# A change to a kernel

A Trainium2 kernel in Tile. Each change is traced through the code before it is run; then its result is given, and at the end why.

## The inputs

From the reference program:

~~~python
D_MODEL = 1024
BATCH = 1
SEQ = 128
DEPTH = 2
DEC_BATCH = 1
DEC_SEQ = 1024
PAST_LEN = 256
GRID_W = 64
N_EVEN = (DEPTH + 1) // 2
N_ODD = DEPTH // 2
DA_HEADS = 4
DA_QK = 64
DA_V = 2 * DA_QK
DA_WIDTH = DA_HEADS * DA_V
S5_WIDTH = D_MODEL - DA_WIDTH
S5_CH = 16
S5_GROUPS = S5_WIDTH // S5_CH
S5_STATE = 64
IN_WIDTH = 3 * DA_WIDTH + S5_WIDTH
POOL_WINDOWS = (2, 4, 8, 16)
POOL_GROUPS = len(POOL_WINDOWS)
POOL_CH = D_MODEL // POOL_GROUPS
FF_HIDDEN = 4 * D_MODEL
N_MOD = 6
ROPE_BASE = 10000.0
Q_BLOCK = 128
EPS = 1e-6
kernel_name = 'hybrid_diffattn_s5_pool_diffusion_step'
~~~

The reference program's inputs, by name, type and shape:

~~~text
x_prompt: float32 [1, 128, 1024]
x_sample: float32 [1, 1024, 1024]
cache_k: float32 [1, 1, 256, 4, 128]
cache_v: float32 [1, 1, 256, 4, 128]
state_s5: float32 [1, 1, 2, 32, 64, 2]
c: float32 [1, 1024]
c_ctx: float32 [1024]
mod_w: float32 [2, 1024, 6144]
mod_b: float32 [2, 6144]
norm_g: float32 [2, 2, 1024]
mix_w_in: float32 [1, 1024, 2048]
mix_w_out: float32 [1, 1024, 1024]
diff_lambda_qk: float32 [1, 4, 64]
diff_subln_g: float32 [1, 128]
s5_lambda_re: float32 [1, 2, 32, 64]
s5_lambda_im: float32 [1, 2, 32, 64]
s5_log_dt: float32 [1, 2, 32]
s5_b_re: float32 [1, 2, 32, 64, 16]
s5_b_im: float32 [1, 2, 32, 64, 16]
s5_c_re: float32 [1, 2, 32, 16, 64]
s5_c_im: float32 [1, 2, 32, 16, 64]
s5_d: float32 [1, 512]
s5_w_glu: float32 [1, 512, 512]
pool_w: float32 [1, 4, 256, 256]
pool_scale: float32 [1, 1024]
ff_w1: float32 [2, 1024, 4096]
ff_w2: float32 [2, 4096, 1024]
final_norm_g: float32 [1024]
~~~

## The kernel

This version passes the check below. Parts that the changes do not touch are left out, as marked.

~~~python
import math
import numpy as np
import concourse.bass as bass
import concourse.tile as tile
from concourse import mybir
from concourse.masks import make_identity
F32 = mybir.dt.float32
F32R = mybir.dt.float32r
I32 = mybir.dt.int32
AF = mybir.ActivationFunctionType
ALU = mybir.AluOpType
AX = mybir.AxisListType
PSUM = bass.MemoryType.PSUM
DRAM = bass.MemoryType.DRAM
D = 1024
KT = 8
TL, TX = 1024, 128
NTOK = TL + TX
NB = 3
BN = 384
BX = BN + 2
HEADS = 4
PAST = 256
KEYS = TL + PAST
G = 32
C8 = 8
NCL, NCX = TL // C8, TX // C8
CX0 = NCL + 2
UC = CX0 + NCX
NPS = 3 * G + 256 + 2 * KT
SLOTS = UC + 1
BBN = 512 + 4 * UC
FF = 4096
NFF = FF // 128
EPS = 1e-6
RB = 3
CV = 5
SC = lambda n: (0, 0) if n < 4 else (2, 2)
PIN = "TPVSA"
PINA = "T"
L0 = (3,)
MI = 4
CMB = "A"
SO = 1
FP = (range(8), range(8), ())
TS = 4
T0 = 1
TABV = (0,)
SH1 = 3
YV = (0,)
GF = (True, True)
SQV = ()
SQP = ()
LS = 4
NS = 22
KH = (0, 3)
KN = {5: 0, 32: 3}
NP = 2
NQ = 0
MODT = (0, 1, 2, 3, 4, 5, 10, 11)
MODV = ((24, 40),)
TB = 3
MB = 2
LAM_INIT = 0.8 - 0.6 * math.exp(-0.3 * 0)
WINDOWS = (2, 4, 8, 16)
MAGIC = 12582912.0
SEGS = [[(0, BN, 0)], [(0, BN, 0)], [(0, 256, 0), (256, BN, 1)]]
def build(nc, tc, a, o, probe=None):
    pinned = set()
    class Engine:
        def __init__(self, name, e):
            self.name, self.e = name, e
        def __getattr__(self, op):
            f = getattr(self.e, op)
            def call(*args, **kw):
                ins = f(*args, **kw)
                if self.name in pinned:
                    tc.keep_in_program_order(ins)
                return ins
            return call
    V, A, T, P, S_ = (Engine(n, e) for n, e in (("V", nc.vector), ("A", nc.scalar), ("T", nc.tensor),
                                                ("P", nc.gpsimd), ("S", nc.sync)))
    dma = S_.dma_start
    dma2 = nc.scalar.dma_start
    def pr(name, ap):
        if probe is not None:
            probe(nc, name, ap)
    class Pool:
        def __init__(self, name, side=None, space=None, waits="tile"):
            kw = dict(name=name, bufs=1)
            if waits is not None:
                kw["reuse_waits"] = waits
            if space is not None:
                kw["space"] = space
            if side is not None:
                kw["side"] = side
            self.cm = tc.tile_pool(**kw)
            self.p = self.cm.__enter__()
        def __call__(self, shape, dt, name, bufs=1, tag=None):
            return self.p.tile(shape, dt, name=name, tag=tag or name, bufs=bufs)
        def close(self):
            self.cm.__exit__(None, None, None)
    def tt(e, out, x, y, op):
        return e.tensor_tensor(out, x, y, op=op)
    def stt(e, out, x, s, y, op0, op1):
        e.scalar_tensor_tensor(out, x, s, y, op0=op0, op1=op1)
# ... lines 107 to 109 left out
    qS = dr([HEADS, 2, 2, 2, 32, NTOK], F32, "qS")
    kS = dr([HEADS, 2, 2, 2, 32, KEYS + TX], F32, "kS")
    vS = dr([HEADS, 128, 11, 128], F32, "vS")
    oS = dr([2, G, 128, 128], F32, "oS")
    mS = dr([G, C8, 16, 128], F32, "mS")
    cS = dr([KT, 128, NTOK], F32, "cS")
    K = Pool("consts", side="left")
# ... lines 117 to 127 left out
    def part(n, pat=None, **kw):
        v = pk_[0][:, off[0]:off[0] + n]
        off[0] += n
        return v.rearrange(pat, **kw) if pat else v
# ... lines 132 to 144 left out
    W = Pool("W", side="left")
    turns = [0]
    def raw_tile(shape, dt=F32):
        turns[0] = (turns[0] + 1) % 3
        return W(shape, dt, "raw", bufs=2) if turns[0] else W(shape, dt, "raw1")
    WA = [Pool("WA", side="left")]
    WB = [2]
    GB = [2]
    YB = [3]
    H = Pool("H", side="left")
    UR = Pool("u", side="left")
    ar8, ai8, ar16, ai16 = (UR([128, 2, G], F32, nm) for nm in ("ar8", "ai8", "ar16", "ai16"))
    def u_tile():
        return UR([128, C8, UC], F32, "U", bufs=4)
    pmm = Pool("pmm", side="left", space=PSUM)
    psn = Pool("psn", side="left", space=PSUM)
    def bcast(ap, shape):
        return ap.to_broadcast(shape)
    def table_set(name):
        return nc.scalar.preload_act_table_set(name)
    table_set("silu_and_others")
    IT = Pool("inT", side="right")
    inT = IT([128, G, 2, 128], F32, "inT")
    S = Pool("s5p", side="right")
# ... lines 169 to 179 left out
    def mod_steps(layer, n, rawp=None, resp=None):
        gp = lambda shape, nm: psn(shape, F32, nm, bufs=GB[0], tag="g")
        pm = []
        raws = {}
        def load(k2):
            raws[k2] = (rawp or (lambda: raw_tile([128, 2, 512])))()
            dma(raws[k2], a["mod_w"][MODT.index(n), k2])
        def quarter(k2):
            if k2 == 0:
                pm.append(gp([128, 512], "pm"))
            if k2 not in raws:
                load(k2)
            raw = raws[k2]
            for j in range(2):
                k = 2 * k2 + j
                g = k % 4
                T.matmul(pm[0][32 * g:32 * g + 32], csil[:, k], raw[:, j], start=k < 4, stop=k >= 4,
                         tile_position=(0, 32 * g))
            if k2 == 3:
                pm.append(ms_tile())
                last_ms[0] = A.activation(pm[1], pm[0], AF.Copy)
        def result():
            ms = pm[1]
            p2 = resp() if resp else gp([128, 4, 2], "p2")
            for j in range(4):
                last_p2[0] = T.matmul(p2[:, j], ms[:, 128 * j:128 * j + 128], sel2, start=True, stop=True)
            tt(V, modc[layer][:, 4 * n:4 * n + 4], p2,
               modb[:, layer, 4 * n:4 * n + 4, None].to_broadcast([128, 4, 2]), ALU.add)
        return [lambda k2=k2: quarter(k2) for k2 in range(4)] + [result, load]
    def mod_chunk(layer, n, rawp=None):
        for f in mod_steps(layer, n, rawp)[:5]:
            f()
    def scale_vec(i):
        layer, half = divmod(i, 2)
        s = modc[layer][:, (3 * half + 1) * 8:(3 * half + 2) * 8]
        stt(V, avec[i], s, 1.0, ng[:, i, :, None].to_broadcast([128, KT, 2]), ALU.add, ALU.mult)
    last_bc = [None]
    last_p2 = [None]
    last_ms = [None]
    def norm_sums(xb, sq, s4, done=False):
        ps = psn([128, BN], F32, "nps", bufs=GB[0], tag="g")
        for k in range(KT):
            if not done:
                A.activation(sq(k), xb[k], AF.Square)
            g = k % 4
            T.matmul(ps[32 * g:32 * g + 32], ones32, sq(k, True), start=k < 4, stop=k >= 4, tile_position=(0, 32 * g))
        A.activation(s4, ps, AF.Copy)
        pb = psn([128, BN], F32, "npb", bufs=GB[0], tag="g")
        last_bc[0] = T.matmul(pb, selbc, s4, start=True, stop=True)
        return pb
    def norm_root(pb, y, u):
        A.activation(y, pb, AF.Ln, bias=epsc)
        A.activation(y, y, AF.Exp, scale=-0.5)
        tt(V, u, y, y, ALU.mult)
        stt(V, u, pb, epsc, u, ALU.add, ALU.mult)
        V.tensor_scalar(u, u, -0.5, 1.5, op0=ALU.mult, op1=ALU.add)
        tt(V, y, y, u, ALU.mult)
        return y
    def sq_tile(more=False):
        last = []
        def sq(k, again=False):
            if not again:
                last[:] = [hid([128, BN], F32, ("ph", "pl")[k % 2]) if more else HP([128, BN], F32, "r", bufs=2)]
            return last[0]
        return sq
    def norm_stats(xb, more=False):
        pb = norm_sums(xb, sq_tile(more), HP([128, BN], F32, "s", bufs=2))
        return norm_root(pb, HP([128, BN], F32, "y", bufs=YB[0]), HP([128, BN], F32, "s", bufs=2))
    def gains(i, b, k0, xs, hi, lo):
        for k, (x_, h_, l_) in enumerate(zip(xs, hi, lo), k0):
            for s0, s1, r in SEGS[b]:
                g, xk = avec[i][:, k, r:r + 1], x_[:, s0:s1]
                act = A.activation(h_[:, s0:s1], xk, AF.Copy, scale=g)
                stt(V, l_[:, s0:s1], xk, g, h_[:, s0:s1], ALU.mult, ALU.subtract)
        return act
    def shift_columns(s, hi, lo):
        A.activation(hi[:, :, BN:BX], s, AF.Copy)
        tt(V, lo[:, :, BN:BX], s, hi[:, :, BN:BX], ALU.subtract)
    parts = lambda t: [t[:, k] for k in range(t.shape[1])]
    def weights(src, shape, scale=None, nm="w", nb=None, pool=None):
        return split(load_raw(src, shape), shape, scale, nm, nb, pool)
    def load_raw(src, shape):
        raw = raw_tile(shape)
        dma(raw, src)
        return raw
    def split(raw, shape, scale=None, nm="w", nb=None, pool=None):
        pool, nb = pool or WA[0], nb or WB[0]
        hi = pool(shape, F32R, nm + "h", bufs=nb)
        lo = pool(shape, F32R, nm + "l", bufs=nb)
        if scale is None:
            A.activation(hi, raw, AF.Copy)
            tt(V, lo, raw, hi, ALU.subtract)
        else:
            A.activation(hi, raw, AF.Copy, scale=scale)
            stt(V, lo, raw, scale, hi, ALU.mult, ALU.subtract)
        return hi, lo
    def mm3(p, w, x, nk, order=None):
        n = 0
        for k in order or range(nk):
            for wi, xi in ((0, 0), (0, 1), (1, 0)):
                last = T.matmul(p, w[wi][:, k], x[xi][k], start=n == 0, stop=n == 3 * nk - 1)
                n += 1
        return last
# ... lines 283 to 286 left out
    def rawx():
        nraw[0] += 1
        if nraw[0] % (RB + MB) < MB:
            t = S([128, C8, UC], F32, "mraw", tag="usm", bufs=2)
            return t.rearrange("p s c -> p (s c)")[:, :1024].rearrange("p (j n) -> p j n", j=2)
        return raw_tile([128, 2, 512])
    def load_x(b, q):
        for i in range(4 * b, 4 * b + 4):
            q(xh[i][:, :, :BN], a["x"][b][:, 2 * (i % 4):2 * (i % 4) + 2])
    scratch = lambda: u_tile().rearrange("p s c -> p (s c)")[:, :BN]
    sqs = {}
    def squares_x(b, ks):
        if b not in sqs:
            sqs[b] = H([128, KT, BX if b else BN], F32, f"sq{b}", tag=f"hi{min(b + 1, 2)}")[:, :, :BN]
        for k in ks:
            if (b, k) in SQV:
                tt(V, sqs[b][:, k], xs[b][k], xs[b][k], ALU.mult)
            elif (b, k) in SQP:
                tt(P, sqs[b][:, k], xs[b][k], xs[b][k], ALU.mult)
            else:
                A.activation(sqs[b][:, k], xs[b][k], AF.Square)
    def sums(b):
        return norm_sums(xs[b], lambda k, again=False: sqs[b][:, k], scratch(), True)
    def root(b, pb):
        ys.append(norm_root(pb, H([128, BN], F32, f"y{b}"), scratch()))
    def split_x(b):
        hi, lo = H([128, KT, BX if b == 2 else BN], F32R, f"hi{b}"), []
        if b == 0:
            squares_x(b, range(2 * LS))
        for n in range(4 * b, 4 * b + 4):
            k = 2 * (n % 4)
            if b == 0 and k + 2 * LS < KT:
                squares_x(b, (k + 2 * LS, k + 2 * LS + 1))
            l_ = H([128, 2, BX if b == 2 else BN], F32R, f"lo{n}", tag=f"x{n - 1 if n else 12}")
            act = gains(0, b, k, xs[b][k:k + 2], parts(hi[:, k:k + 2]), parts(l_))
            if b == 2:
                shift_columns(modc[0][:, k:k + 2], hi[:, k:k + 2], l_)
            lo.extend(parts(l_))
        hb.append((parts(hi), lo))
        return act
    res = lambda: psA([128, 4, 128], F32, "pt", bufs=2)[:, :, :2]
# ... lines 328 to 350 left out
        V.tensor_scalar(k, t, 1.4426950408889634, MAGIC, op0=ALU.mult, op1=ALU.add)
# ... lines 352 to 355 left out
        V.tensor_scalar(p, r, cf[7], None, op0=ALU.mult)
        for i in (6, 5, 4, 3, 2, 1):
            stt(V, p, p, cf[i], r, ALU.add, ALU.mult)
        V.tensor_scalar(p, p, 1.0, None, op0=ALU.add)
        V.tensor_scalar(k, k, 127.0 + 8388608.0, None, op0=ALU.add)
        V.tensor_scalar(k.bitcast(I32), k.bitcast(I32), 23, None, op0=ALU.logical_shift_left)
# ... lines 362 to 370 left out
    dt_ = ex1[:, :G]
    tt(V, lamn, ex1[:, G + 1:G + 2], ex1[:, G:G + 1], ALU.subtract)
    V.tensor_scalar(lamn, lamn, -LAM_INIT, None, op0=ALU.add)
    lre, lim = prm[:, 0], prm[:, 1]
# ... lines 375 to 384 left out
    V.tensor_scalar(kk, kk, MAGIC, None, op0=ALU.add)
    V.tensor_scalar(kk, kk, -MAGIC, None, op0=ALU.add)
    arg = S([128, 2, G], F32, "arg")
    angb = ang[:, None, :].to_broadcast([128, 2, G])
    c1 = 6.28125
    c2 = float(np.float32(2 * math.pi - c1))
    c3 = 2 * math.pi - c1 - c2
    stt(V, arg, kk, -c1, angb, ALU.mult, ALU.add)
    stt(V, arg, kk, -c2, arg, ALU.mult, ALU.add)
    stt(V, arg, kk, -c3, arg, ALU.mult, ALU.add)
# ... lines 395 to 401 left out
    tt(V, pw[:, :, 1], trig, mag[:, None, :].to_broadcast([128, 2, G]), ALU.mult)
    def cmul(e, ore, oim, xr, xi, yr, yi, tmp, neg_im=False):
        tt(e, ore, xr, yr, ALU.mult)
        tt(e, tmp, xi, yi, ALU.mult)
        tt(e, ore, ore, tmp, ALU.subtract)
        tt(e, oim, xr, yi, ALU.mult)
        tt(e, tmp, xi, yr, ALU.mult)
        tt(e, oim, oim, tmp, ALU.add)
# ... lines 410 to 420 left out
    tt(V, ai16, ai8, ai8, ALU.mult)
    tt(V, ar16, ar16, ai16, ALU.subtract)
    stt(V, ai16, ar8, 2.0, ai8, ALU.mult, ALU.mult)
    fden = S([128, 3, G], F32, "fden")
# ... lines 425 to 436 left out
    tt(V, fden[:, 2], am1, lim, ALU.mult)
    tt(V, ff[:, 1], ff[:, 1], fden[:, 2], ALU.subtract)
    tt(V, ff, ff, fden[:, 0:1].to_broadcast([128, 2, G]), ALU.mult)
    bb = UR([128, BBN], F32, "bb")[:, :2 * (G + 1) * 16].rearrange("p (r g h) -> p r g h", r=2, h=16)
# ... lines 441 to 468 left out
    def table(src, pwr, g0, n, x, tmp):
        sh = [128, n, C8, 16]
        q = lambda j: pwr[:, j, :, g0:g0 + n].rearrange("p s g -> p g s")[:, :, :, None].to_broadcast(sh)
        w = lambda j: src[j][:, g0:g0 + n, None, :].to_broadcast(sh)
        return x[:, 0], x[:, 1], tmp.rearrange("p (g s h) -> p g s h", g=n, s=C8), q, w
# ... lines 474 to 486 left out
    def project(w, b):
        p = pmm([128, BX], F32, "pmm", bufs=4)
        last = mm3(p[:, :BX if b == 2 else BN], w, hb[b], KT)
        if b == 2:
            cf = K([128, 2], F32, "pcf", bufs=2)
            A.activation(cf, p[:, BN:BX], AF.Copy)
            return p[:, :BN], last, cf
        return p[:, :BN], last
    U = [u_tile() for i in range(4)]
    when = iter(((0, 1), (2,), (3,), (4, 5), (6,), (7,)))
    for pair in range(2):
        us_ = []
        for i in range(2 * pair, 2 * pair + 2):
            if i >= 2:
                wu.append(weights(a["w_in"][i], [128, KT, 128]))
            usm = S([128, C8, UC], F32, "usm", bufs=2)
            V.memset(usm[:, :, NCL:CX0], 0.0)
            us_.append(usm)
        for b in range(NB):
            for i in range(2 * pair, 2 * pair + 2):
                usm = us_[i % 2]
                p, lastu, *cf = project(wu[i], b)
                for s0, s1, q in SEGS[b]:
                    c0 = 48 * b + s0 // C8 + 2 * q
                    ud = usm[:, :, c0:c0 + (s1 - s0) // C8].rearrange("p s c -> p c s")
                    tt(V, ud, p[:, s0:s1].rearrange("p (c s) -> p c s", s=C8),
                       ys[b][:, s0:s1].rearrange("p (c s) -> p c s", s=C8), ALU.mult)
                if b == 2:
                    for c0, c1, q in ((0, NCL, 0), (CX0, UC, 1)):
                        A.activation(usm[:, :, c0:c1], usm[:, :, c0:c1], AF.Identity, bias=cf[0][:, q:q + 1])
                    dma2(uS[128 * i:128 * i + 128], usm)
                    us = uS[128 * i:128 * i + 128].rearrange("(g h) s c -> s h g c", h=16)
# ... lines 519 to 524 left out
    R = Pool("mix", side="left")
    ST = R([128, G, 2, SLOTS], F32, "ST").rearrange("p g r s -> p r g s")
    def carry(e, g0, n, m, t1, t2):
        k = UC // 2
        cur, nxt = ST[:, :, g0:g0 + n, 2 - m:2 - m + 2 * k - 1:2], ST[:, :, g0:g0 + n, 3 - m:3 - m + 2 * k - 1:2]
        sh = [128, 2, n, k]
        tt(e, t1, cur, ar8[:, :, g0:g0 + n, None].to_broadcast(sh), ALU.mult)
        tt(e, t2, cur[:, ::-1], ai8[:, :, g0:g0 + n, None].to_broadcast(sh), ALU.mult)
        tt(e, t1, t1, t2, ALU.add)
        tt(e, nxt, nxt, t1, ALU.add)
    wq = {}
    def proj_load(i):
        if i < 12:
            wq[i] = W([128, KT, 128], F32, "raw1")
            dma(wq[i], a["w_in"][4 + i])
    def proj_split(i):
        if i < 12:
            wq[i] = split(wq[i], [128, KT, 128], scale=0.125 if i % 3 == 0 else None)
# ... lines 543 to 545 left out
    pin_ = Pool("pin", side="right", space=PSUM)
    cvv = W([128, 2, 2, 3, UC // 2], F32, "cvv", tag="raw", bufs=2)
    cvp = H([128, 2, 2, 1, UC // 2], F32, "cvp", tag="x11")
    ms_tile = lambda: H([128, 512], F32, "ms", tag="x11")
    for gi, g0 in enumerate(range(0, G, 3)):
        n = min(3, G - g0)
        for ri in range(2):
            p = pin_([128, 3, UC], F32, "pin", bufs=2)
            for j in range(n):
                g = g0 + j
                T.matmul(p[:, j], inT[:, g, ri], U[g // 8][:, g % 8], start=True, stop=True)
            s = ST[:, ri, g0:g0 + n]
            A.activation(s[0:64, :, 1:UC + 1], p[0:64, :n], AF.Copy)
# ... lines 559 to 568 left out
    RP = Pool("rope", side="right")
# ... lines 570 to 573 left out
    A.activation(ncim, ncim, AF.Copy, scale=-1.0)
    def s5_table(i):
# ... lines 576 to 578 left out
        def products():
            e = V if i in TABV else P
            tt(e, xr, q(0), w(0), ALU.mult)
            tt(e, tmp, q(1), w(1), ALU.mult)
            tt(e, xr, xr, tmp, ALU.add)
            tt(e, xi, q(0), w(1), ALU.mult)
            tt(e, tmp, q(1), w(0), ALU.mult)
            tt(e, xi, xi, tmp, ALU.subtract)
        def windows():
            for r, x in enumerate((xr, xi)):
                dma(oS[r, g0:g0 + 2].rearrange("g p m -> p g m"), x.rearrange("p g s h -> p g (s h)"))
            pk = psn([128, 512], F32, "pk", bufs=GB[0], tag="g")
            for reg in range(3):
                for ri in range(2):
                    for gi in range(2):
# ... lines 594 to 596 left out
                        co = 32 * gi + (64 if reg == 0 else 0)
                        ro = slice(co, co + 32)
                        if reg == 0:
                            o_, l_, r_, rp = pk[ro, 0:112], bw[64:128], x[64:128, 16:128], 64
# ... lines 601 to 612 left out
        return products, windows
    cos = RP([128, NTOK], F32, "cos")
    sin = RP([128, NTOK], F32, "sin")
    dma(cos, a["cos"])
    dma(sin, a["sin"])
    rp = lambda shape, dt, name: RP(shape, dt, name, bufs=3, tag="rp")
    def scan_step(j):
        sh = [128, 2, G]
# ... lines 621 to 625 left out
        else:
            cur, nxt, ar, ai = ST[:, :, :, 2 * j], ST[:, :, :, 2 * j + 2], ar16, ai16
        t1 = RP(sh, F32, "sc1")
        t2 = RP(sh, F32, "sc2")
        tt(V, t1, cur, ar, ALU.mult)
        tt(V, t2, cur[:, ::-1], ai, ALU.mult)
# ... lines 632 to 638 left out
    def finish(f):
        if late[0]:
            late[0]()
        late[0] = f
    def keys_in(h):
        kk_ = H([128, 2, PAST], F32R, "chl", tag="x11") if h in KH else rp([128, 2, PAST], F32R, "chl")
        raw = kk_.bitcast(F32)[:, 1]
        dma(raw, a["cache_k"][h])
        def last():
            A.activation(kk_[:, 0], raw, AF.Copy)
            tt(V, kk_[:, 1], raw, kk_[:, 0], ALU.subtract)
            dma(kS[h].rearrange("i x m r c -> (x m r) i c")[:, :, TL:KEYS], kk_.bitcast(F32))
        finish(last)
    step = [0]
    def scan(n):
        for _ in range(n):
            if step[0] < NCL // 2:
                scan_step(step[0])
                step[0] += 1
    def unscaled(b, p, cf, z):
        tt(V, z, p, ys[b], ALU.mult)
        scan(SC(n)[0])
        for s0, s1, q in SEGS[b]:
            A.activation(z[:, s0:s1], z[:, s0:s1], AF.Identity, bias=cf[:, q:q + 1])
    def qk_block(h, kind, b, p, cf, mid):
# ... lines 664 to 674 left out
        def last():
# ... lines 676 to 678 left out
                hl = rp([128, 2, BN], F32R, "zz")
            A.activation(hl[:, 0], z, AF.Copy)
            tt(V, hl[:, 1], z, hl[:, 0], ALU.subtract)
            x = hl.bitcast(F32)
            if kind == 0:
                dma(qS[h].rearrange("i x m r c -> (x m r) i c")[:, :, b * BN:(b + 1) * BN], x)
                return
            kd = kS[h].rearrange("i x m r c -> (x m r) i c")
            if b < 2:
                dma(kd[:, :, b * BN:(b + 1) * BN], x)
            else:
                dma(kd[:, :, 768:1024], x[:, :, 0:256])
                dma(kd[:, :, KEYS:KEYS + TX], x[:, :, 256:384])
        finish(last)
    def v_block(h, b, p, cf, mid):
        zz = rp([128, 2, BN], F32, "vz")
        z, vv = zz[:, 0], zz[:, 1].rearrange("p (t e) -> p t e", t=3)
        unscaled(b, p, cf, z)
        mid()
        scan(SC(n)[1])
        def last():
            if b == 2:
                dma(o["nv"][h], z[:, 256:384])
            pt = pvt([128, 3, 128], F32, "pvt", bufs=1)
            for j in range(3):
                T.transpose(pt[:, j], z[:, 128 * j:128 * j + 128], ident)
            A.activation(vv, pt, AF.Copy)
            if b < 2:
                dma(vS[h][:, 3 * b:3 * b + 3], vv)
            else:
                dma(vS[h][:, 6:8], vv[:, 0:2])
                dma(vS[h][:, 10:11], vv[:, 2:3])
        finish(last)
    def out_tiles(oc):
        if oc % 2 == 0:
            m = UR([128, BBN], F32, "mE", tag="bb")
            ori = S3([128, 2, 4, 128], F32, "ori", tag="craw")
            return (ori[:, 0], ori[:, 1]), m[:, :512].rearrange("p (g x) -> p g x", g=4), (
                UR([128, 2, 2, UC], F32, "E", tag="pout"), m[:, 512:].rearrange("p (r g c) -> p r g c", r=2, g=2))
        ori = [S3([128, 4, 128], F32, nm, tag="in_ri", bufs=2) for nm in ("orr", "oii")]
        return ori, S3([128, 4, 128], F32, "mt"), [W([128, 2, 2, UC], F32, "E", tag="raw", bufs=2) for _ in range(2)]
    def out_load(oc, ori, mt):
        g0 = 4 * oc
        for r, x in enumerate(ori):
            dma(x, oS[r, g0:g0 + 4].rearrange("g p m -> p g m"))
        dma(mt, mS[g0:g0 + 4].rearrange("g s h x -> (s h) g x"))
    def out_states(oc, g2, E):
        gg = 4 * oc + 2 * g2
        A.activation(E[0:64], ST[0:64, :, gg:gg + 2, 0:UC], AF.Copy)
        A.activation(E[64:128, :, :, 0:NCL], ST[64:128, :, gg:gg + 2, 0:NCL][:, :, :, ::-1], AF.Copy)
        A.activation(E[64:128, :, :, CX0:UC], ST[64:128, :, gg:gg + 2, CX0:UC][:, :, :, ::-1], AF.Copy)
        V.memset(E[64:128, :, :, NCL:CX0], 0.0)
    def out_products(oc, ori, mt, E):
        orr, oii = ori
        g0 = 4 * oc
        for g2 in range(2):
            p = psn([128, 2, UC], F32, "py", bufs=GB[0], tag="g")
            for j in range(2):
                gi = 2 * g2 + j
                g = g0 + gi
                T.matmul(p[:, j], orr[:, gi], E[g2][:, 0, j], start=True, stop=False)
                T.matmul(p[:, j], oii[:, gi], E[g2][:, 1, j], start=False, stop=False)
                T.matmul(p[:, j], mt[:, gi], U[g // 8][:, g % 8], start=False, stop=True)
            yb = S3([128, 2, UC], F32, "yb", tag=("in_t", "kt")[g2])
            A.activation(yb, p, AF.Copy)
            dma(yS[g0 + 2 * g2:g0 + 2 * g2 + 2].rearrange("g p c -> p g c"), yb)
    hd = {}
    def load_head(h):
        Q = [HB([128, NTOK], F32R, f"Q{m}", bufs=2) for m in range(2)]
        Kd = [HB([128, KEYS + TX], F32R, f"Kd{m}", bufs=2) for m in range(2)]
        Kl = HB([128, KEYS + TX], F32R, "Kl", bufs=2)
        Vv = HB([128, 11, 128], F32, "Vv", bufs=2)
        l1 = HB([128, 9], F32, "l1", bufs=2)
        hd[h] = (Q, Kd, Kl, Vv, l1)
        cast = P.dma_start
        cast(Q[0], qS[h, :, :, 0])
        for half in range(2):
            cast(Kd[0][64 * half:64 * half + 64], kS[h, 0, :, 0])
        yield
        cast(Kl[0:64], kS[h, 1, :, 0])
        cast(Q[1][0:64], qS[h, 1, :, 1])
        yield
        cast(Q[1][64:128], qS[h, 0, :, 1])
        cast(Kd[1][0:64], kS[h, 0, :, 1])
        yield
        cast(Kd[1][64:128], kS[h, 0, :, 1])
        cast(Kl[64:128], kS[h, 1, :, 1])
        yield
        dma(Vv[:, 0:8], vS[h][:, 0:8])
        dma(Vv[:, 10:11], vS[h][:, 10:11])
        dma(Vv[:, 8:10], a["cache_v"][h].rearrange("p (t e) -> p t e", t=2))
    mods, tabs, outs = {}, {}, {}
    tab_at = lambda m: T0 + 5 * m // TS
    mraw = lambda: W([128, 2, 512], F32, "raw", bufs=2)
    def mod_load(j):
        i, j = divmod(j, 4)
        if i < 4:
            if j == 0:
                mods[i] = mod_steps(0, MODT[4 + i], mraw)
            mods[i][5](j)
    def before(n):
        i, k = divmod(n - 3 * MI, 3)
        if 0 <= i < 4:
            for j in ((0,), (1,), (2, 3))[k]:
                mods[i][j]()
                mod_load(4 * i + j + 2)
        if k == 1 and 1 <= i < 5:
            mods[i - 1][4]()
        for m in range(G // 2):
            if tab_at(m + 2) == n:
                tabs[m][1]()
        oc = n - NS - 2
        if 0 <= oc < 8:
            out_products(oc, *outs.pop(oc))
    def after(n):
        i, k = divmod(n, 3)
        for m in range(G // 2):
            if tab_at(m) == n:
                tabs[m] = s5_table(m)
                tabs[m][0]()
        oc = n - NS
        if 0 <= oc < 8:
            assert step[0] >= NCL // 2
            ori, mt, E = outs[oc] = out_tiles(oc)
            out_load(oc, ori, mt)
    def post(n):
        oc = n + 1 - NS
        if 0 <= oc < 8:
            assert step[0] >= NCL // 2
            for g2 in range(2):
                carry(V, 4 * oc + 2 * g2, 2, 2, *(RP([128, 2, 2, UC // 2], F32, nm) for nm in ("sc1", "sc2")))
        oc = n - NS
        if 0 <= oc < 8:
            for g2 in range(2):
                out_states(oc, g2, outs[oc][2][g2])
    mod_load(0)
    mod_load(1)
    n, loads = 0, None
    for i in range(12):
        h, kind = divmod(i, 3)
        if i == 1:
            pinned.update(PIN)
        proj_load(i + 1)
        w, cf = wq.pop(i), None
        for b in (2, 0, 1):
            p, last, *c = project(w, b)
            cf = c[0] if c else cf
            before(n)
            if n in KN:
                keys_in(KN[n])
            (qk_block if kind < 2 else v_block)(h, *((kind,) if kind < 2 else ()), b, p, cf, lambda: after(n))
            post(n)
            if b == 2:
                proj_split(i + 1)
            if n == NS + 9:
                S3.close()
                R.close()
                UR.close()
                HB = Pool("heads", side="right")
                loads = load_head(0)
            if loads:
                next(loads, None)
            n += 1
        if kind == 1 and h not in KH:
            keys_in(h)
        if step[0] == NCL // 2:
            step[0] += 1
            sfin = RP([128, 2, G], F32, "sfin")
            V.tensor_copy(sfin, ST[:, :, :, UC])
            dma(o["ns"], sfin)
    finish(None)
    for _ in loads:
        pass
    pinned.clear()
    tc_ln0.__exit__(None, None, None)
    pvt.close()
    psn.close()
    pmm.close()
    H.close()
    WA[0].close()
    BA = Pool("blkA", side="left")
    ga = [BA([128, KT, BX], F32R, "blk", bufs=3) for _ in range(NB)]
    AT = Pool("att", side="right")
    pS = Pool("pS", side="left", space=PSUM)
    ofs = {}
    last_set = [None]
    SP = [pS([128, KEYS], F32, f"SP{m}") for m in range(2)]
    pT = Pool("pT", side="right", space=PSUM)
    work = [(h, qb) for h in range(HEADS) for qb in range(9)]
    st = {}
    cur = {}
    def scores(i, m):
        h, qb = work[i]
        Q, Kd, Kl, Vv, l1 = hd[h]
        q0 = 128 * qb
        if m == 0:
            cur[i] = (AT([128, 2], F32, "nm", bufs=2), AT([128, 2], F32, "ll", bufs=2), [])
        nm, ll, ee = cur[i]
        if qb < 8:
            cuts, n, k0 = ((0, 512), (512, 1024), (1024, KEYS)), KEYS, 0
        else:
            cuts, n, k0 = ((0, TX),), TX, KEYS
        pr_ = slice(64 * m, 64 * m + 64)
        for c0, c1 in cuts:
            T.matmul(SP[m][:, c0:c1], Q[m][:, q0:q0 + 128], Kd[m][:, k0 + c0:k0 + c1], start=True, stop=False)
            T.matmul(SP[m][:, c0:c1], Q[m][pr_, q0:q0 + 128], Kl[pr_, k0 + c0:k0 + c1], start=False, stop=True)
    def top(i, m):
        n = KEYS if work[i][1] < 8 else TX
        V.tensor_reduce(cur[i][0][:, m:m + 1], SP[m][:, 0:n], AX.X, ALU.max, negate=True)
    def exps(i, m):
        nm, ll, ee = cur[i]
        n = KEYS if work[i][1] < 8 else TX
        e = AT([128, KEYS], F32, f"e{m}", bufs=4 - 2 * m)
        last_set[0] = A.activation(e[:, :n], SP[m][:, 0:n], AF.Exp, bias=nm[:, m:m + 1], accum_out=ll[:, m:m + 1])
        ee.append(e[:, :n])
    def ratio(i):
        h, qb = work[i]
        ll = cur[i][1]
        cf = AT([128, 1], F32, "cf", bufs=2)
        V.reciprocal(cf, ll[:, 1:2])
        V.tensor_scalar(cf, cf, ll[:, 0:1], lamn, op0=ALU.mult, op1=ALU.mult)
        V.tensor_copy(hd[h][4][:, qb:qb + 1], ll[:, 0:1])
        cur[i] = (cf, cur[i][2])
    def combine(i):
        cf, ee = cur.pop(i)
        A.activation(ee[1], ee[1], AF.Identity, scale=cf)
        tt(P, ee[0], ee[0], ee[1], ALU.add)
        st[i] = ee[0]
    wt = {}
    def turn(i, k0):
        if k0 == 0:
            wt[i] = AT([128, 10, 128], F32, "wt", bufs=2)
        n = 4 if work[i][1] < 8 else 1 - k0 // 4
        if n == 0:
            return
        pt = pT([128, 4, 128], F32, "tp", bufs=2)
        for j in range(n):
            T.transpose(pt[:, j], st[i][:, 128 * (k0 + j):128 * (k0 + j + 1)], ident)
        if k0 == 4:
            V.tensor_copy(wt[i][:, k0:k0 + n], pt[:, :n])
        else:
            A.activation(wt[i][:, k0:k0 + n], pt[:, :n], AF.Copy)
    def values(t, i):
        po = pT([128, 4, 128], F32, "tp", bufs=2)
        two = t < nw and work[t][1] < 8
        if two:
            for j in range(2):
                T.transpose(po[:, j], st[t][:, 128 * (8 + j):128 * (9 + j)], ident)
        if i >= 0:
            h, qb = work[i]
            Vv = hd[h][3]
            nk = 10 if qb < 8 else 1
            for k in range(nk):
                T.matmul(po[:, 2], wt[i][:, k], Vv[:, k if qb < 8 else 10], start=k == 0, stop=k == nk - 1)
        def copies():
            if two:
                A.activation(wt[t][:, 8:10], po[:, 0:2], AF.Copy)
            if i >= 0:
                if h not in ofs:
                    ofs[h] = RP([128, 9, 128], F32, "of", tag=("cos", "sin")[h % 2]), AT([128, 4, 9], F32, "vv", bufs=2)
                A.activation(ofs[h][0][:, qb], po[:, 2], AF.Copy)
        def squares():
            if i >= 0:
                of, vv = ofs[h]
                V.scalar_tensor_tensor(AT([128, 128], F32, "sq"), of[:, qb], 1.0, of[:, qb], op0=ALU.mult,
                                       op1=ALU.mult, accum_out=vv[:, 3, qb:qb + 1])
        return copies, squares
    def head_norm(h):
        l1, (of, vv) = hd[h][4], ofs[h]
        v, y, u, ss = (vv[:, j] for j in range(4))
        stt(V, v, l1, EPS * 128.0, l1, ALU.mult, ALU.mult)
        tt(V, v, v, ss, ALU.add)
        V.tensor_scalar(v, v, 1.0 / 128.0, None, op0=ALU.mult)
        V.tensor_scalar(y.bitcast(I32), v.bitcast(I32), 1, None, op0=ALU.logical_shift_right)
        V.tensor_scalar(y.bitcast(I32), y.bitcast(I32), -1.0, float(0x5F3759DF), op0=ALU.mult, op1=ALU.add)
        for n in range(4):
            if n % 2 == 0:
                yield
            tt(V, u, y, y, ALU.mult)
            tt(V, u, u, v, ALU.mult)
            V.tensor_scalar(u, u, -0.5, 1.5, op0=ALU.mult, op1=ALU.add)
            tt(V, y, y, u, ALU.mult)
        for b in range(NB):
            yield
            ob = of[:, 3 * b:3 * b + 3]
            tt(V, ob, ob, y[:, 3 * b:3 * b + 3, None].to_broadcast([128, 3, 128]), ALU.mult)
            yield
            pb = pT([128, 4, 128], F32, "tp", bufs=2)
            for j in range(3):
                T.transpose(pb[:, j], ob[:, j], ident)
            og = rp([128, 3, 128], F32, "og")
            A.activation(og, pb[:, :3], AF.Copy, scale=sgc)
            dma(cS[h][:, b * BN:(b + 1) * BN], og.rearrange("p j q -> p (j q)"))
    sgc = AT([128, 1], F32, "sgc")
    V.tensor_scalar(sgc, subg, 1.0 - LAM_INIT, None, op0=ALU.mult)
    def s5_gelu(i):
        uf = AT([128, C8, UC], F32, "uf")
        yf = AT([128, C8, UC], F32, "yf")
        dma(uf, uS[128 * i:128 * i + 128])
        for g in range(8):
            dma(yf[16 * g:16 * g + 16], yS[8 * i + g].rearrange("(t x) c -> x t c", t=C8))
        yield
        stt(V, yf, uf, dskip[:, i:i + 1], yf, ALU.mult, ALU.add)
        yield
        A.activation(uf, yf, AF.Square)
        yield
        P.tensor_scalar(uf, uf, 0.044715, 1.0, op0=ALU.mult, op1=ALU.add)
        tt(P, uf, uf, yf, ALU.mult)
        yield
        A.activation(uf, uf, AF.Tanh, scale=math.sqrt(2.0 / math.pi))
        yield
        stt(V, uf, uf, 1.0, yf, ALU.add, ALU.mult)
        yield
        segs = []
        for u0, u1, b, c0 in ((0, 48, 0, 0), (48, 96, 1, 0), (96, 128, 2, 0), (CX0, UC, 2, 256)):
            c1 = c0 + 8 * (u1 - u0)
            segs.append((uf[:, :, u0:u1], ga[b][:, i, c0:c1].rearrange("p (c s) -> p s c", s=C8),
                         ga[b][:, 4 + i, c0:c1].rearrange("p (c s) -> p s c", s=C8)))
        for u, hv, lv in segs:
            A.activation(hv, u, AF.Copy, scale=0.5)
        yield
        for u, hv, lv in segs:
            stt(V, lv, u, 0.5, hv, ALU.mult, ALU.subtract)
    def side_work():
        for i in range(4):
            yield from s5_gelu(i)
        yield
        for j in range(4):
            wgl.append(weights(a["w_glu"][j], [128, 4, 128], nm=f"g{j}", nb=1, pool=AT))
            yield
    nw = len(work)
    wgl = []
    side = side_work()
    loads, norms, done = None, [], None
    turns = [-1] * L0[0]
    for i in range(nw):
        turns.append(i)
        if i in L0[1:]:
            turns.append(-1)
    turns.append(nw)
    v = tv = -1
    for i, t in enumerate(turns):
        if i == 1:
            pinned.update(PINA)
        v, tv = (tv, t) if t >= 0 else (-1, tv)
        if i < nw:
            h, qb = work[i]
            scores(i, 0)
            top(i, 0)
        if done:
            done[0]()
        if 1 <= i <= nw:
            ratio(i - 1)
        if done:
            done[1]()
        if 0 <= t < nw:
            turn(t, 0)
        if i < nw:
            scores(i, 1)
            top(i, 1)
        if 0 <= t < nw:
            turn(t, 4)
        if i < nw:
            exps(i, 0)
        if SO and i >= 2:
            next(side, None)
        if 1 <= i <= nw:
            combine(i - 1)
        if i < nw:
            exps(i, 1)
        if not SO and i >= 2:
            next(side, None)
        done = values(t, v) if t >= 0 else None
        for _ in range(2):
            if norms and next(norms[0], 0) == 0:
                norms.pop(0)
        if v >= 1 and work[v - 1][1] == 8:
            norms.append(head_norm(work[v - 1][0]))
        if i < nw:
            if qb == 3 and h + 1 < HEADS:
                loads = load_head(h + 1)
            if loads:
                next(loads, None)
    done[0]()
    done[1]()
    pinned.clear()
    norms.append(head_norm(HEADS - 1))
    for g in norms + [side]:
        for _ in g:
            pass
    for b in range(NB):
        so = []
        for i in range(4):
            p = SP[i % 2][:, :BN]
            mm3(p, wgl[i], (parts(ga[b][:, 0:4, :BN]), parts(ga[b][:, 4:8, :BN])), 4)
            st_ = HB([128, KEYS], F32, "sgo", tag=("Kd0", "Kd1", "Kl")[(4 * b + i) % 3], bufs=2)
            sg, s = st_[:, 0:BN], st_[:, BN:2 * BN]
            last_set[0] = A.activation(sg, p, AF.Tanh, scale=0.5)
            tt(V, s, ga[b][:, i, :BN], ga[b][:, 4 + i, :BN], ALU.add)
            V.tensor_scalar(sg, sg, 0.5, 0.5, op0=ALU.mult, op1=ALU.add)
            tt(V, s, s, sg, ALU.mult)
            so.append(s)
        for i in range(4):
            A.activation(ga[b][:, i, :BN], so[i], AF.Copy)
            tt(V, ga[b][:, 4 + i, :BN], so[i], ga[b][:, i, :BN], ALU.subtract)
    pT.close()
    pS.close()
    AT.close()
    HB.close()
    RP.close()
    XP = Pool("xp", side="left")
    BB = Pool("blkB", side="left")
    HP = Pool("hid", side="right")
    psn = Pool("ps2", side="left", space=PSUM)
    GB[0] = 2
    YB[0] = 3
    with tc.issue_after(last_set[0].ins):
        lnexp = table_set("natural_log_exp_and_others")
    tc_ln = tc.issue_after(lnexp.ins)
    tc_ln.__enter__()
    WA[0] = Pool("W1", side="right")
    W2 = Pool("W2", side="right")
    WB[0] = 3
    p1 = lambda shape: psn(shape, F32, "p1", bufs=2)
    p2 = lambda shape: psn(shape, F32, "p2", bufs=4)
    hid = lambda shape, dt, nm: HP(shape, dt, nm, bufs=4)
    cb = HP([128, 2, D], F32, "cb")
    def kinds():
        for r in range(2):
            for hf in range(2):
                p = p1([128, 512])
                for k in range(4):
                    T.matmul(p[:, 128 * k:128 * k + 128], csil[:, 4 * hf + k, r:r + 1].to_broadcast([128, 128]),
                             ident, start=True, stop=True)
                A.activation(cb[:, r, 512 * hf:512 * hf + 512], p, AF.Copy)
    nv = [0]
    def mod_vec(layer, t):
        raw = raw_tile([128, D])
        dma(raw, a["mod_v"][nv[0]])
        nv[0] += 1
        for r in range(2):
            V.scalar_tensor_tensor(HP([128, D], F32, "mj"), raw, 1.0, cb[:, r], op0=ALU.mult, op1=ALU.mult,
                                   accum_out=modc[layer][:, t, r:r + 1])
    def mod_bias(layer, t0, t1):
        m = modc[layer][:, t0:t1]
        tt(V, m, m, modb[:, layer, t0:t1, None].to_broadcast([128, t1 - t0, 2]), ALU.add)
    x, ah = [], []
    blk2 = lambda: (BA([128, KT, BX], F32R, "blk", bufs=3), BB([128, KT, BX], F32R, "blk", bufs=3))
    for b in range(NB):
        t = BB([128, KT, BX], F32R, "blk", bufs=3)
        for k in range(4):
            src = hid([128, BN], F32, ("ph", "pl")[k % 2])
            dma(src, cS[k][:, b * BN:(b + 1) * BN])
            A.activation(t[:, k, :BN], src, AF.Copy)
            tt(V, t[:, 4 + k, :BN], src, t[:, k, :BN], ALU.subtract)
        ah.append(t)
        x.append(XP([128, KT, BN], F32, f"x{b}"))
        dma(x[b], a["x"][b])
    def mm_cat(p, w, b):
        n = 0
        for k in (4, 5, 6, 7, 0, 1, 2, 3):
            t, j = (ah[b], k) if k < 4 else (ga[b], k - 4)
            for wi, xi in ((0, 0), (0, 1), (1, 0)):
                T.matmul(p, w[wi][:, k], t[:, 4 * xi + j, :BN], start=n == 0, stop=n == 23)
                n += 1
    def add_to(b, k, p, gate):
        for s0, s1, r in SEGS[b]:
            stt(V, x[b][:, k, s0:s1], p[:, s0:s1], gate[:, k, r:r + 1], x[b][:, k, s0:s1], ALU.mult, ALU.add)
    rr = [None] * NB
    def norm_block(i, b):
        hi, lo = blk2()
        gains(i, b, 0, parts(x[b]), parts(hi), parts(lo))
        if b == 0:
            shift_columns(modc[i // 2][:, 24 * (i % 2):24 * (i % 2) + 8], hi, lo)
        rr[b] = norm_stats(parts(x[b]))
        return hi, lo
    def norm_pieces(i, b, out, first):
        hi, lo = blk2()
        out.append((hi, lo))
        y = rr[b] = HP([128, BN], F32, "y", bufs=YB[0])
        def split_(k):
            gains(i, b, k, *(parts(t[:, k:k + 2]) for t in (x[b], hi, lo)))
            if b == 0 and k == KT - 2:
                shift_columns(modc[i // 2][:, 24 * (i % 2):24 * (i % 2) + 8], hi, lo)
        if first:
            for k in range(0, KT, 2):
# ... lines 1165 to 1177 left out
    for n, (d, b) in enumerate(order):
# ... lines 1179 to 1185 left out
        for dd in range(d, min(d + 2, KT)):
            if dd not in wo:
                wo[dd] = weights(a["w_out"][dd], [128, KT, 128], nm="w2", nb=3, pool=W2)
        p = p2([128, BN])
        mm_cat(p, wo[d], b)
# ... lines 1191 to 1197 left out
    def mlp(layer, h, after, extra=None):
# ... lines 1199 to 1201 left out
        def second(w2, b, hd_):
            for d in range(KT):
                p = p2([128, BN])
                n = 0
                for j in range(2):
                    for wi, hi_ in ((0, 0), (0, 1), (1, 0)):
                        T.matmul(p, w2[j][wi][:, d], hd_[j][hi_], start=n == 0, stop=n == 5)
                        n += 1
                add_to(b, d, p, gate)
        for c in range(NFF // 2):
            w1 = [weights(a["w1"][layer, 2 * c + j], [128, KT, 128]) for j in range(2)]
            w2 = []
            for j in range(2):
                raw = raw_tile([128, KT, 128])
                dma(raw, a["w2"][layer, 2 * c + j].rearrange("p (k m) -> p k m", k=KT))
                hi = W2([128, KT, 128], F32R, "w2h", bufs=3)
                lo = W2([128, KT, 128], F32R, "w2l", bufs=3)
                A.activation(hi, raw, AF.Copy)
                tt(V, lo, raw, hi, ALU.subtract)
                w2.append((hi, lo))
            cf = []
            for b in range(NB):
                hh = []
                for j in range(2):
# ... lines 1226 to 1239 left out
                    pl = hid([128, BN], F32R, "pl")
                    tt(V, pl, s, ph, ALU.subtract)
                    hh.append((ph, pl))
                if extra is not None:
# ... lines 1244 to 1252 left out
    def after_mlp0(b):
        if b == 0:
            scale_vec(2)
            scale_vec(3)
            tt(V, gps, modc[1][:, 16:24], pscale[:, :, None].to_broadcast([128, KT, 2]), ALU.mult)
        if b < 2:
            hs.append(norm_block(2, b))
        else:
            nps.append(norm_pieces(2, 2, hs, True))
            next(nps[0])
    def mods_1(c, b):
        if c < 12:
            for t in ((0, 1), (2,), (3,))[b]:
                mod_vec(1, 4 * c + t)
            if c == 11 and b == 2:
                mod_bias(1, 0, 48)
# ... lines 1269 to 1275 left out
    dma(band, a["band"])
    pws = [weights(a["pool_w"][i], [128, 4, 256], nm="w2", nb=3, pool=W2) for i in range(2)]
    yn = list(rr)
    def shift_products(r):
# ... lines 1280 to 1292 left out
    def window_products(i):
# ... lines 1294 to 1303 left out
        py = psn([128, 1], F32, "py", bufs=GB[0], tag="g")
        T.matmul(py, yr, ones32[0:1, 0:1], start=True, stop=True)
        yc = HP([128, 1], F32, "yc", bufs=3)
        A.activation(yc, py, AF.Copy)
# ... lines 1308 to 1335 left out
    def window_means(i, ys):
        s0 = 112 * i if i < 9 else TL
        c0, c1 = (8 if 0 < i < 9 else 0), (120 if i < 8 else 128)
        for hf in range(2):
            p = p2([128, 4, 128])
            for d in range(4):
                g = 2 * hf + d // 2
                T.matmul(p[:, d, c0:c1], ys[g][:, 128 * (d % 2):128 * (d % 2) + 128], band[:, g, c0:c1],
                         start=True, stop=True)
            for d in range(4):
                dd = 4 * hf + d
                t0 = s0 + c0
                while t0 < s0 + c1:
                    b_ = t0 // BN
                    t1 = min(s0 + c1, (b_ + 1) * BN)
                    xs = x[b_][:, dd, t0 - b_ * BN:t1 - b_ * BN]
                    r = int(i == 9)
# ... lines 1353 to 1365 left out
    def final(b):
        y = norm_stats(parts(x[b]), b > 0)
        for k in range(KT):
            xk = x[b][:, k]
            if k not in FP[b]:
                stt(V, xk, xk, ng[:, 4, k:k + 1], y, ALU.mult, ALU.mult)
            else:
                A.activation(xk, xk, AF.Copy, scale=ng[:, 4, k:k + 1])
                tt(P, xk, xk, y, ALU.mult)
            dma(o["y"][b][:, k], xk)
# ... lines 1376 to 1387 left out
def rope_perm():
    p = np.zeros(128, np.int64)
    for m in range(2):
        for half in range(2):
            for r in range(16):
                i = m * 32 + half * 16 + r
                p[i] = m * 64 + half * 32 + r
                p[i + 64] = m * 64 + half * 32 + r + 16
    return p
# ... lines 1397 to 1413 left out
def band_table():
    e = np.zeros((128, 4, 128), np.float32)
    for g, w in enumerate(WINDOWS):
        for t in range(128):
            lo, hi = max(t - w // 2, 0), min(t + w // 2, 128)
            e[lo:hi, g, t] = np.float32(1.0) / np.float32(hi - lo)
            e[t, g, t] -= np.float32(1.0)
    return e
def layouts(inp):
# ... lines 1423 to 1461 left out
    wg = inp["s5_w_glu"][0]
    a["w_glu"] = c(np.stack([sta(wg[:, 128 * d:128 * d + 128]) for d in range(4)]))
    a["w1"] = c(inp["ff_w1"].reshape(2, KT, 128, NFF, 128).transpose(0, 3, 2, 1, 4))
    a["w2"] = c(inp["ff_w2"].reshape(2, NFF, 128, D))
# ... lines 1466 to 1472 left out
OUTS = {"y": (NB, 128, KT, BN), "nk": (HEADS, 128, TX), "nv": (HEADS, 128, TX), "ns": (128, 2, G)}
def results(r):
    c = np.ascontiguousarray
    tok = r["y"].transpose(0, 3, 2, 1).reshape(NTOK, D)
    perm = rope_perm()
    nk = np.empty_like(r["nk"])
    nk[:, perm] = r["nk"]
    return (c(tok[TL:][None]), c(tok[:TL][None]), c(nk.transpose(2, 0, 1)[None, None]),
            c(r["nv"].transpose(2, 0, 1)[None, None]),
            c(r["ns"].reshape(2, 64, 2, G).transpose(0, 3, 1, 2)[None, None]))
def kernel(**inputs):
# ... lines 1484 to 1486 left out
    arrays = layouts(inp)
    nc = bacc.Bacc("TRN2", target_bir_lowering=False, num_devices=1)
    a = {n: nc.dram_tensor(f"in_{n}_dram", v.shape, mybir.dt.from_np(v.dtype), kind="ExternalInput").ap()
         for n, v in arrays.items()}
    o = {n: nc.dram_tensor(f"out_{n}_dram", s, F32, kind="ExternalOutput").ap() for n, s in OUTS.items()}
# ... lines 1492 to 1496 left out
~~~

## The check

Each version is built for the chip and then run in the instruction-level simulator with its race detector on. The run must end, and the outputs must be finite and agree with the reference within bounds. A version can fail by a data race, a semaphore race, a deadlock, NaN or inf, wrong values, a read of memory that it has not written, or a refusal by the build. The simulator fills memory that was never written with NaN and refuses most reads of bytes that still belong to an earlier tile. Tile gives a tile its slot at its first write; tiles of one tag take their slots in the order in which the code first writes them, while other ready work may be reordered; a deadlock over slots is found when the kernel is built.

## Change 1, to the kernel above

~~~diff
--- before.py
+++ after.py
@@ -746,7 +746,7 @@
     def load_head(h):
         Q = [HB([128, NTOK], F32R, f"Q{m}", bufs=2) for m in range(2)]
         Kd = [HB([128, KEYS + TX], F32R, f"Kd{m}", bufs=2) for m in range(2)]
-        Kl = HB([128, KEYS + TX], F32R, "Kl", bufs=2)
+        Kl = KL[h % 2]
         Vv = HB([128, 11, 128], F32, "Vv", bufs=2)
         l1 = HB([128, 9], F32, "l1", bufs=2)
         hd[h] = (Q, Kd, Kl, Vv, l1)
@@ -755,14 +755,14 @@
         for half in range(2):
             cast(Kd[0][64 * half:64 * half + 64], kS[h, 0, :, 0])
         yield
-        cast(Kl[0:64], kS[h, 1, :, 0])
+        cast(Kl[0][0:64], kS[h, 1, :, 0])
         cast(Q[1][0:64], qS[h, 1, :, 1])
         yield
         cast(Q[1][64:128], qS[h, 0, :, 1])
         cast(Kd[1][0:64], kS[h, 0, :, 1])
         yield
         cast(Kd[1][64:128], kS[h, 0, :, 1])
-        cast(Kl[64:128], kS[h, 1, :, 1])
+        cast(Kl[1][64:128], kS[h, 1, :, 1])
         yield
         dma(Vv[:, 0:8], vS[h][:, 0:8])
         dma(Vv[:, 10:11], vS[h][:, 10:11])
@@ -835,6 +835,10 @@
                 R.close()
                 UR.close()
                 HB = Pool("heads", side="right")
+                KL = [[HB([128, KEYS + TX], F32R, f"Kl{j}{m}") for m in range(2)] for j in range(2)]
+                for kl in KL:
+                    for m in range(2):
+                        P.memset(kl[m].bitcast(F32)[64 - 64 * m:128 - 64 * m], 0.0)
                 loads = load_head(0)
             if loads:
                 next(loads, None)
@@ -878,10 +882,9 @@
             cuts, n, k0 = ((0, 512), (512, 1024), (1024, KEYS)), KEYS, 0
         else:
             cuts, n, k0 = ((0, TX),), TX, KEYS
-        pr_ = slice(64 * m, 64 * m + 64)
         for c0, c1 in cuts:
             T.matmul(SP[m][:, c0:c1], Q[m][:, q0:q0 + 128], Kd[m][:, k0 + c0:k0 + c1], start=True, stop=False)
-            T.matmul(SP[m][:, c0:c1], Q[m][pr_, q0:q0 + 128], Kl[pr_, k0 + c0:k0 + c1], start=False, stop=True)
+            T.matmul(SP[m][:, c0:c1], Q[m][:, q0:q0 + 128], Kl[m][:, k0 + c0:k0 + c1], start=False, stop=True)
     def top(i, m):
         n = KEYS if work[i][1] < 8 else TX
         V.tensor_reduce(cur[i][0][:, m:m + 1], SP[m][:, 0:n], AX.X, ALU.max, negate=True)
@@ -1071,7 +1074,7 @@
         for i in range(4):
             p = SP[i % 2][:, :BN]
             mm3(p, wgl[i], (parts(ga[b][:, 0:4, :BN]), parts(ga[b][:, 4:8, :BN])), 4)
-            st_ = HB([128, KEYS], F32, "sgo", tag=("Kd0", "Kd1", "Kl")[(4 * b + i) % 3], bufs=2)
+            st_ = HB([128, KEYS], F32, "sgo", tag=("Kd0", "Kd1")[(4 * b + i) % 2], bufs=2)
             sg, s = st_[:, 0:BN], st_[:, BN:2 * BN]
             last_set[0] = A.activation(sg, p, AF.Tanh, scale=0.5)
             tt(V, s, ga[b][:, i, :BN], ga[b][:, 4 + i, :BN], ALU.add)
~~~

### Trace

1. The diff, hunk by hunk.
 - `load_head`: `Kl = KL[h % 2]` replaces a fresh `HB` tile of tag `Kl`, `bufs=2`.
 - The two casts now go to `Kl[0][0:64]` and `Kl[1][64:128]`.
 - At `n == NS + 9` (31), four `HB` tiles `Kl00, Kl01, Kl10, Kl11` of [128, 1408] F32R are made. `P.memset` zeroes one half of each.
 - `scores`: the second matmul contracts over 128 rows rather than the 64 of `pr_`, with `Kl[m]` as moving operand.
 - GLU tail: `sgo` rotates over `Kd0`, `Kd1` only.

2. Are the zero halves the right ones? `64 - 64 * m:128 - 64 * m` gives rows 64:128 for m=0 and 0:64 for m=1. The casts fill 0:64 of `Kl[0]` and 64:128 of `Kl[1]`. Together all 128 rows of each tile are written, so no unwritten row reaches a matmul.

3. Arithmetic. `Q[0]` takes `qS[h, :, :, 0]`: rows 0:64 are the high part, rows 64:128 the low part. The old second term was Q rows 0:64 times `kS[h, 1, :, 0]`. The new one adds low-part rows times zero. For m=1, `Q[1][64:128]` is the high part and `Q[1][0:64]` the low, which meets zeros. Finite values times 0.0 add nothing, so the sums match. Start and stop flags and the 512, 512, 256 column cuts are unchanged.

4. Reuse over heads. Head 2 writes `KL[0]` again, in the load that starts at `qb == 3` of head 1; its last readers are head 0's `scores`, traced before. The accesses are to one tile, and Tile tracks write-after-read on a tile's history and emits the semaphore. The zero half is touched by no later cast, so it stays zero for heads 0 and 2, and likewise for 1 and 3.

5. Could the pinned Pool queue lock up? `pinned.update(PIN)` includes P, so the memsets stay ahead of the casts of `load_head(0)`. They wait for the bytes of pools closed just above. The readers of those bytes, `out_products` for oc=7 in `before(31)` among them, are traced earlier and need no later Pool instruction. No cycle follows.

6. Memset legality: GpSimd writes SBUF, with start partition 64 or 0 and 64 rows, through an F32 view of a 4-byte tile. Whether the builder objects to an F32-written zero feeding an F32R matmul, the Trainium skill does not say; nothing is rested on it.

7. The `sgo` tag: [128, 1280] F32 is 5120 bytes and fits the 5632-byte `Kd` slots. Per `b` four tiles are taken, two of `Kd0` and two of `Kd1`, with `bufs=2`. All four live in `so` until the last loop of that `b`, so four slots serve four tiles. For the next `b` the earlier ones have had their last read. No slot deadlock there.

8. Space. `HB` grows by two tiles of 5632, that is 11264 bytes per partition. Is there room while `AT` is open? The pools alive then are `K` and `W`, `BA` on the left, `RP`, `HB`, `AT` on the right.
 - `HB`: Q 4 × 4608 = 18432; Kd 4 × 5632 = 22528; Kl now 4 × 5632 = 22528; Vv 2 × 5632 = 11264; l1 2 × 36 = 72. Sum 74824.
 - `AT`: `e0` 4 × 5120 and `e1` 2 × 5120 = 30720; `wt` 2 × 5120 = 10240; `uf`, `yf` 2 × 4672 = 9344 (UC = 146); `g0..g3` high and low 8 × 2048 = 16384; `sq` 512; `vv` 288; `nm`, `ll`, `cf`, `sgc` 44. Sum 67532.
 - `RP`: `cos`, `sin` 9216; `rp` 3 × 3072 = 9216; `sc1`, `sc2` at `[128, 2, 2, UC // 2]` 2 × 1168 = 2336; `sfin` 256. Sum 21024.
 - `BA`: 3 × 8 × 386 × 4 = 37056.
 - `W`: `raw` 2 × 4096 and `raw1` 4096 = 12288.
 Total 212724, without `K`, without padding, and without tiles on lines left out.

9. Limit: the Trainium skill's SBUF page gives 224 KiB active per partition less a 16 KiB DMA-descriptor scratch, about 208 KiB. That leaves about 100 bytes for `K`. Is `K` smaller than that? `modc` is two layers of 48 × 2 floats, 768 bytes, written early and still read in the final MLP. `ident`, a 128-column fp32 identity for `T.transpose`, is 512 bytes, used from `v_block` until `kinds`. Of the printed pools only `K` and `W` stay open over that range, and `W`'s printed tags hold staging data. The declarations of the constants are left out, but these bytes must be resident anyway, and 1280 already exceeds that.

10. Does the passing version agree with this count? Before the change the total is 201460, leaving about 11,400 for `K` and unseen tiles, so it fits. The later phase gives a cross-check: `XP` 36864, `BA` and `BB` 74112, `W` 12288, `W1` and `W2` 49152, and `HP` with `cb`, `mj`, `ph`, `pl`, `s`, `r`, `y` about 35000, near 207000 without `K`. It too lies just under 208 KiB, which supports both the limit and a `K` of a few KiB.

11. Can anything in the score phase be absent from the peak? `HB.close()` and `RP.close()` come after `AT.close()`; `BA` is opened before `AT` and its blocks are filled by `s5_gelu`; `WA`, `H`, `R`, `UR`, `S3` are closed and not counted. Tags hold their slots for the life of the pool, so `wgl` and `e` coexist.

12. Weighing. Values, coverage, ordering and the `sgo` rotation all close. The extra 11264 bytes put the attention phase at 212724 plus at least 1280, over about 208 KiB by a kilobyte or more. The forecast is that the build stops for want of SBUF when the `AT` tiles are placed, before any simulation. The remaining doubt is the exact limit the builder applies.

Verdict before the run: the build refuses it (chance of passing: 13 in 100).

### Result

The version was refused by the build.

~~~text
ValueError: Not enough space for pool "att" with 66.15625 kb per partition, max_allocated=0 in MemoryType.SB. There was 61.8125 kb per partition left
  Pool allocated at kernel.py:98
  line 1496, in kernel: build(nc, tc, a, o)
  line 1389, in build: K.close()
  line 102, in close: self.cm.__exit__(None, None, None)
~~~

## Trying a fix

Steps 8 to 12 found it: pool "att" wants 66.15625 KiB where 61.8125 are left, 4448 bytes short, after the two extra Kl tiles took 11264. Placing g2 and g3, 4096 bytes each, in the finished uf and yf slots frees 8192 without touching KL.

~~~diff
--- before.py
+++ after.py
@@ -1008,5 +1008,9 @@
         yield
         for j in range(4):
-            wgl.append(weights(a["w_glu"][j], [128, 4, 128], nm=f"g{j}", nb=1, pool=AT))
+            gp = AT
+            if j > 1:
+                gt = AT([128, 2, 4, 128], F32R, "gt", tag=("uf", "yf")[j - 2])
+                gp = lambda shape, dt, nm, bufs: gt[:, int(nm[-1] == "l")]
+            wgl.append(weights(a["w_glu"][j], [128, 4, 128], nm=f"g{j}", nb=1, pool=gp))
             yield
     nw = len(work)
~~~

The att pool should fall to 58.15625 KiB, under 61.8125. Each 4096-byte pair fits a 4672-byte slot. Every s5_gelu use of uf and yf is traced before g2 and g3 are written, and only T is pinned there, so no slot cycle is expected. The remaining risk is what the space error hid: the F32 memset feeding F32R matmuls, or a pool elsewhere. These weigh moderately against passing. Chance of passing: 74 in 100.

The patched version passed the check.

The run confirms that the smaller pool fits and that the F32 memsets are accepted; it was not run on a chip. The patch cures the fault and keeps the change whole. In return, the writes of `g2` and `g3` now wait for the last uses of `uf` and `yf`, in that order, in `s5_gelu(3)`. `g0` and `g1` keep their own slots.

## Why change 1 failed

The rule comes from the build's refusal: all the tag slots of a pool must fit in the partition beside the pools already open. Before the change the rotating tag `Kl` held two slots, which left 6816 bytes more than "att" needs; `KL` took more than that slack, and `HB` stays open until after `AT.close()`. The shortage is real, and the patch removes it for the check.

On a chip. The build refuses this version, so no program exists and nothing reaches a chip.

The trace in hindsight. The forecast was right. Step 8 decided it with the byte sums, together with the limit and the lower bound for `K` in step 9. One detail of step 9 is off: `mod_vec(1, 4 * c + t)` writes layer 1 of `modc` only after attention, so not all 768 bytes are written early. Layer 0's 384 bytes with `ident`, 896, already exceed what was left for `K`. Step 8's 67532 bytes for `AT` is 212 short of the build's 67744; the step had left padding out.

Step 9 rested on constants whose declarations are left out and used only a lower bound of 1280 bytes. That put the overshoot at about 1,200 bytes at least, and the true one is 4448.

The refusal settles that the space does not suffice; the limit itself, step 12's doubt, is not in the message. The patched version keeps the F32 memsets that feed F32R matmuls and passed, so the build's acceptance, open in step 6, is settled too.

To carry over. When a change turns a rotating tag into more resident tiles, add up in bytes every pool open at the same time, at each phase in which the grown pool is open; here 11264 extra bytes met a slack of 6816.
